# A change to a kernel

A Trainium2 kernel in Tile. Each change is traced through the code before it is run; then its result is given, and at the end why.

## The inputs

From the reference program:

~~~python
D_MODEL = 2048
BATCH = 1
SEQ = 256
DEPTH = 1
GRID_W = 64
CTX_LEN = 256
N_MIXERS = 2
S5_GROUP = 16
S5_GROUPS = D_MODEL // S5_GROUP
S5_STATE = 64
S5_DT_MIN = 0.001
S5_DT_MAX = 0.1
HG_HEADS = 16
HG_DK = D_MODEL // HG_HEADS
HG_DV = D_MODEL // HG_HEADS
HG_CHUNK = 32
MLP_HIDDEN = 4 * D_MODEL
NORM_EPS = 1e-6
kernel_name = "hybrid_s5_hgrn2_prefix_dit"
_drawn_inputs = setup_inputs
def setup_inputs(seed: int = 0) -> dict:
    key = jax.random.key(seed)
    ks = iter(jax.random.split(key, 32))
    d = D_MODEL
    n_s5 = (DEPTH + N_MIXERS - 1) // N_MIXERS
    n_hg = DEPTH // N_MIXERS
    f32 = jnp.float32
    def nrm(shape, scale):
        return scale * jax.random.normal(next(ks), shape, f32)
    def gain(shape):
        return 1.0 + 0.05 * jax.random.normal(next(ks), shape, f32)
    return {
        "x": nrm((BATCH, SEQ, d), 1.0),
        "c": nrm((BATCH, d), 1.0),
        "ctx": nrm((BATCH, CTX_LEN, d), 1.0),
        "c_ctx": nrm((d,), 1.0),
        "w_mod": nrm((DEPTH, d, 6 * d), 0.5 * d ** -0.5),
        "b_mod": nrm((DEPTH, 6 * d), 0.02),
        "norm_mix_pre": gain((DEPTH, d)),
        "norm_mix_post": gain((DEPTH, d)),
        "norm_mlp_pre": gain((DEPTH, d)),
        "norm_mlp_post": gain((DEPTH, d)),
        "w_mlp_in": nrm((DEPTH, d, MLP_HIDDEN), d ** -0.5),
        "w_mlp_out": nrm((DEPTH, MLP_HIDDEN, d), MLP_HIDDEN ** -0.5),
        "s5_a_re": -0.5 + nrm((n_s5, 2, S5_GROUPS, S5_STATE), 0.01),
        "s5_a_im": math.pi * jnp.arange(S5_STATE, dtype=f32) + nrm((n_s5, 2, S5_GROUPS, S5_STATE), 0.01),
        "s5_log_dt": jax.random.uniform(next(ks), (n_s5, 2, S5_GROUPS), f32,
                                        math.log(S5_DT_MIN), math.log(S5_DT_MAX)),
        "s5_b_re": nrm((n_s5, 2, S5_GROUPS, S5_STATE, S5_GROUP), (2 * S5_GROUP) ** -0.5),
        "s5_b_im": nrm((n_s5, 2, S5_GROUPS, S5_STATE, S5_GROUP), (2 * S5_GROUP) ** -0.5),
        "s5_c_re": nrm((n_s5, 2, S5_GROUPS, S5_GROUP, S5_STATE), S5_STATE ** -0.5),
        "s5_c_im": nrm((n_s5, 2, S5_GROUPS, S5_GROUP, S5_STATE), S5_STATE ** -0.5),
        "s5_d": nrm((n_s5, d), 1.0),
        "s5_w_glu": nrm((n_s5, d, 2 * d), d ** -0.5),
        "hg_w_in": nrm((n_hg, d, 5 * d), d ** -0.5),
        "hg_lb_raw": nrm((2, n_hg, HG_HEADS * HG_DK), 0.1),
        "hg_o_norm": gain((n_hg, d)),
        "hg_w_out": nrm((n_hg, d, d), d ** -0.5),
    }
def setup_inputs(seed=0):
    import zlib
    import numpy as np
    out = dict(_drawn_inputs(seed))
    spreads = {}
    factors = {'ctx': 95.424,
     'c_ctx': 166.944,
     'norm_mix_pre': 3.328,
     'norm_mix_post': 3.592,
     'norm_mlp_pre': 3.552,
     'norm_mlp_post': 3.723,
     's5_a_re': 200.0,
     's5_a_im': 4.012,
     's5_log_dt': 4.585,
     's5_b_re': 4.807,
     's5_b_im': 4.799,
     's5_c_re': 4.79,
     's5_c_im': 4.796}
    for name, (base, spread) in spreads.items():
        noise = np.random.default_rng([zlib.crc32(name.encode()), seed]).standard_normal(out[name].shape)
        drawn = base * np.exp(spread * noise) if base else spread * noise
        out[name] = __import__('jax').numpy.asarray(drawn.astype(out[name].dtype))
    for name, factor in factors.items():
        out[name] = (out[name] * factor).astype(out[name].dtype)
    return out
~~~

## The kernel

This version passes the check below. Parts that the changes do not touch are left out, as marked.

~~~python
import math
from contextlib import ExitStack
import concourse.bass as bass
import concourse.tile as tile
from concourse import mybir
from concourse._compat import with_exitstack
F32 = mybir.dt.float32
F32R = mybir.dt.float32r
AF = mybir.ActivationFunctionType
ALU = mybir.AluOpType
PSUM = bass.MemoryType.PSUM
D = 2048
T = 256
G = 128
H = 16
P = 64
L = 8
C = T // L
HID = 4 * D
KT = D // 128
NQ = 4
GQ = G // NQ
BQ = GQ // 8
EPS = 1e-6
RAWBUFS = 3
UNITS = (6, 6, 4)
PI = math.pi
MAGIC = 12582912.0
SIN_LIM = 3.1415925
TWO_PI = (6.28125, 1.9350051879882812e-3, 3.019915981956753e-7)
class Done(Exception):
    pass
class Plan:
    def __init__(self, start):
        self.free = dict(start)
        self.tasks = []
        self.rings = {}
    def ring(self, name, slots):
        self.rings[name] = ([], sorted(slots), [])
    def add(self, eng, dur, fn, after=(), prio=0, take=(), give=(), lag=0.25):
        t = dict(eng=eng, dur=dur, fn=fn, prio=prio, take=take, give=give, lag=lag, n=len(self.tasks), ready=0.0, kids=[], wait=0)
        for a in after:
            p, l = a if isinstance(a, tuple) else (a, None)
            if l is None:
                l = (0.0 if eng == "PE" else 0.13) if p["eng"] == eng and eng != "SP" else p["lag"]
            p["kids"].append((t, l))
            t["wait"] += 1
        for r in take:
            self.rings[r][2].append(t)
        self.tasks.append(t)
        return t
    def run(self, verbose=None, dry=False):
        cand = {e: [] for e in self.free}
        for t in self.tasks:
# ... lines 55 to 91 left out
def body(tc, nc, I, O, dbg=None):
    ctx = ExitStack()
    with ctx:
        _body(ctx, tc, nc, I, O, dbg or {})
def _body(ctx, tc, nc, I, O, dbg):
    V, S, A, PE, GP = nc.vector, nc.sync, nc.scalar, nc.tensor, nc.gpsimd
    ctx.enter_context(tc.manual_schedule())
    def tt(eng, out, a, b, op):
        eng.tensor_tensor(out=out, in0=a, in1=b, op=op)
    mark = dbg.get("mark", lambda l: None)
    def act(out, in_, f=AF.Copy, **kw):
        A.activation(out=out, in_=in_, func=f, **kw)
    const = ctx.enter_context(tc.tile_pool(name="const", bufs=1))
    rawp = ctx.enter_context(tc.tile_pool(name="raw", bufs=1))
    RB = RAWBUFS
    ident = const.tile([128, 128], F32, name="ident")
    selh = const.tile([128, 128], F32, name="selh")
    m8 = const.tile([128, 8], F32, name="m8")
    sel4 = const.tile([128, 4], F32, name="sel4")
    cst = const.tile([128, 2 * KT + 30], F32, name="cst")
    epst = const.tile([128, 1], F32, name="epst")
    bcol = const.tile([128, 3, 16], F32, name="bcol")
    evg = const.tile([128, 512], F32, name="evg")
    shc = const.tile([128, 4, 4], F32, name="shc")
# ... lines 116 to 120 left out
    def kitem(kind, kt):
        return (("k", kind, kt), I["wk"][kt * 128:(kt + 1) * 128, (kind - 2) * D:(kind - 1) * D], [128, D])
# ... lines 123 to 141 left out
    if limit:
        items = [it for it in items if it[0][0] in limit]
    order = {it[0]: n for n, it in enumerate(items)}
    def load_to(n):
        while nload[0] < min(n, len(items)):
            key, src, shape = items[nload[0]]
            t = rawp.tile([128, 2048], F32, tag="raw", bufs=RB, name="raw")
# ... lines 149 to 157 left out
    def take(key):
        load_to(order[key] + 1)
        return loaded.pop(key)
    def done(key):
        load_to(order[key] + 1 + RB)
    pzt = ExitStack()
    zt = pzt.enter_context(tc.tile_pool(name="zt", bufs=1, side="right"))
    xz = [zt.tile([128, 2048], F32, name=f"xz{q}") for q in range(NQ)]
    NB = G // 8
    unit_of, first_of = [], []
    for n, nb in enumerate(UNITS):
        first_of.append(len(unit_of))
        unit_of += [n] * nb
    GUM = max(UNITS) * 8
    p1 = ExitStack()
    with p1:
        sb = p1.enter_context(tc.tile_pool(name="s5", bufs=1))
        pp = p1.enter_context(tc.tile_pool(name="ps5", bufs=1, space=PSUM))
        def pst(tag, bufs, name=None):
            return pp.tile([128, 512], F32, tag=tag, bufs=bufs, name=name or tag)
        Qr = sb.tile([128, NB, L, 8], F32, name="Qr")
        Qi = sb.tile([128, NB, L, 8], F32, name="Qi")
        Pr = sb.tile([128, NB, L, 8], F32, name="Pr")
        Pn = sb.tile([128, NB, L, 8], F32, name="Pn")
        ARS = sb.tile([128, 5, 2, 2, G], F32, name="ARS")
        rb = sb.tile([128, 3, G], F32, name="rb")
        rs = sb.tile([128, 64], F32, name="rs")
        dd = sb.tile([64, 32, H], F32, name="dd")
        vecs = {}
        nbg = [0]
        bct = {}
        def load_bc(n, b):
            bct[n, b] = sb.tile([128, 2, 8, H], F32, tag="bc" + n, bufs=2, name="bc" + n)
            S.dma_start(bct[n, b].rearrange("p r g h -> p r (g h)"), I["bc"][b, 0 if n == "b" else 1])
        pre = ExitStack()
        sq = pre.enter_context(tc.tile_pool(name="pre", bufs=1))
        are = sq.tile([128, G], F32, name="are")
        aim = sq.tile([128, G], F32, name="aim")
        ldt = sq.tile([128, G], F32, name="ldt")
        cc = sq.tile([128, KT, 2], F32, name="cc")
        m16 = sq.tile([64, H], F32, name="m16")
        dcol = sq.tile([64, 32], F32, name="dcol")
        selr = sq.tile([128, 128], F32, name="selr")
        sels = sq.tile([128, 32], F32, name="sels")
# ... lines 202 to 204 left out
        S.dma_start(cc, I["cond"])
        S.dma_start(sels, I["sels"])
        for q in range(NQ):
            S.dma_start(xz[q].rearrange("p (g i c) -> p g i c", g=GQ, i=2), I["xs"][:, q * GQ:(q + 1) * GQ])
        for n in "bsc":
            load_bc(n, 0)
        S.dma_start(ident, I["ident"])
        S.dma_start(selr, I["selr"])
        load_to(RB)
        for dst, src in ((m8, "m8"), (selh, "selh"), (rb, "rb"), (m16, "m16"), (dcol, "dcol"), (bcol, "bcol"), (sel4, "sel4")):
            S.dma_start(dst, I[src])
        V.memset(cst, 0.0)
        V.memset(epst, EPS)
        def tmp(name, shape=None):
            return sq.tile(shape or [128, G], F32, name=name)
# ... lines 220 to 223 left out
        V.tensor_tensor(out=xr, in0=are, in1=dt, op=ALU.mult)
        V.tensor_tensor(out=xi, in0=aim, in1=dt, op=ALU.mult)
        th, ex = tmp("th"), tmp("ex")
        act(th, xr, AF.Tanh, scale=0.5)
        act(ex, xr, AF.Exp)
        nr = tmp("nr")
        V.tensor_scalar(out=nr, in0=xi, scalar1=1.0 / (2 * PI), scalar2=MAGIC, op0=ALU.mult, op1=ALU.add)
        V.tensor_scalar(out=nr, in0=nr, scalar1=-MAGIC, scalar2=None, op0=ALU.add)
        for k in TWO_PI:
            V.scalar_tensor_tensor(out=xi, in0=nr, scalar=-k, in1=xi, op0=ALU.mult, op1=ALU.add)
        V.tensor_scalar(out=xi, in0=xi, scalar1=SIN_LIM, scalar2=-SIN_LIM, op0=ALU.min, op1=ALU.max)
        sn, sh = tmp("sn"), tmp("sh")
        act(sn, xi, AF.Sin)
        act(sh, xi, AF.Sin, scale=0.5)
        act(cst[:, 0:2 * KT], cc.rearrange("p k i -> p (k i)"), AF.Silu)
        mark('rms')
        ssum = pst("tr", 2, "ssum")
        for q in range(NQ):
            for b in range(BQ):
                s2 = sq.tile([128, 512], F32, tag="s2", bufs=6, name="s2")
# ... lines 244 to 247 left out
        V.scalar_tensor_tensor(out=e1, in0=ex, scalar=1.0, in1=th, op0=ALU.add, op1=ALU.mult)
        V.tensor_scalar(out=ep_, in0=e1, scalar1=1.0, scalar2=None, op0=ALU.add)
        V.tensor_tensor(out=sh, in0=sh, in1=sh, op=ALU.mult)
        V.tensor_tensor(out=sh, in0=sh, in1=ep_, op=ALU.mult)
        V.scalar_tensor_tensor(out=nre, in0=sh, scalar=-2.0, in1=e1, op0=ALU.mult, op1=ALU.add)
        li = tmp("li")
        V.tensor_tensor(out=li, in0=ep_, in1=sn, op=ALU.mult)
# ... lines 255 to 257 left out
        def g8(a):
            return a.rearrange("p (b g) -> p b g", g=8)
        V.tensor_scalar(out=pr[:, :, 0], in0=g8(nre), scalar1=1.0, scalar2=None, op0=ALU.add)
        V.tensor_copy(pi[:, :, 0], g8(li))
        def cmul(eng, o, a, b, conj=False):
            n = o[0].shape
            t = cm[eng][:, :, 0] if len(n) == 3 else cm[eng][:, :, :n[2]]
            tt(eng, o[0], a[0], b[0], ALU.mult)
            tt(eng, t, a[1], b[1], ALU.mult)
            tt(eng, o[0], o[0], t, ALU.add if conj else ALU.subtract)
            tt(eng, o[1], a[1], b[0], ALU.mult)
            tt(eng, t, a[0], b[1], ALU.mult)
            tt(eng, o[1], o[1], t, ALU.subtract if conj else ALU.add)
        def at(z, j):
            return z[0][:, :, j], z[1][:, :, j]
        def span(z, i, j):
            return z[0][:, :, i:j], z[1][:, :, i:j]
        def rept(z, j, n):
            return tuple(w[:, :, j:j + 1].to_broadcast([128, NB, n, 8]) for w in z)
        p_, q_ = (pr, pi), (qr, qi)
        cmul(V, at(p_, 1), at(p_, 0), at(p_, 0))
        cmul(V, at(p_, 3), at(p_, 1), at(p_, 1))
        cmul(GP, at(p_, 2), at(p_, 0), at(p_, 1))
        cmul(GP, span(p_, 4, 8), span(p_, 0, 4), rept(p_, 3, 4))
        den, t0, t1 = tmp("den"), tmp("t0"), tmp("t1")
        V.tensor_tensor(out=den, in0=are, in1=are, op=ALU.mult)
        V.tensor_tensor(out=t0, in0=aim, in1=aim, op=ALU.mult)
        V.tensor_tensor(out=den, in0=den, in1=t0, op=ALU.add)
        V.reciprocal(out=den, in_=den)
        V.tensor_tensor(out=t0, in0=nre, in1=are, op=ALU.mult)
        V.tensor_tensor(out=t1, in0=li, in1=aim, op=ALU.mult)
        V.tensor_tensor(out=t0, in0=t0, in1=t1, op=ALU.add)
        V.tensor_tensor(out=qr[:, :, 0], in0=g8(t0), in1=g8(den), op=ALU.mult)
        V.tensor_tensor(out=t0, in0=li, in1=are, op=ALU.mult)
        V.tensor_tensor(out=t1, in0=nre, in1=aim, op=ALU.mult)
        V.tensor_tensor(out=t0, in0=t1, in1=t0, op=ALU.subtract)
        V.tensor_tensor(out=qi[:, :, 0], in0=g8(t0), in1=g8(den), op=ALU.mult)
        cmul(V, at(q_, 1), at(q_, 0), at(p_, 0), True)
        cmul(V, span(q_, 2, 4), span(q_, 0, 2), rept(p_, 1, 2), True)
        cmul(V, span(q_, 4, 8), span(q_, 0, 4), rept(p_, 3, 4), True)
        for dst, src in ((Qr, qr), (Qi, qi)):
            act(dst[0:64], src[0:64, :, ::-1])
            act(dst[64:128], src[64:128])
        sr = sq.tile([128, 64], F32, name="sr")
        V.tensor_reduce(out=sr, in_=ssum.rearrange("p (a b) -> p b a", a=8), axis=mybir.AxisListType.X, op=ALU.add)
        sr2 = pst("tr", 2, "sr2")
        PE.matmul(sr2[:, :64], selr, sr, start=True, stop=True)
        act(rs, sr2[:, :64], AF.Sqrt, scale=1.0 / D, bias=epst)
        sqr = [tmp(f"sq{n}") for n in range(3)]
        for m in range(5):
            ar, ai = ARS[:, m, 0], ARS[:, m, 1]
# ... lines 309 to 318 left out
            V.tensor_scalar(out=ai[:, 0], in0=ai[:, 1], scalar1=-1.0, scalar2=None, op0=ALU.mult)
        V.reciprocal(out=rs, in_=rs)
        for dst, src, sg_ in ((Pr, pr, 1.0), (Pn, pi, -1.0)):
            act(dst[0:64], src[0:64], scale=sg_)
            act(dst[64:128], src[64:128, :, ::-1], scale=sg_)
        tt(GP, dd, dcol.unsqueeze(2).to_broadcast([64, 32, H]), m16.unsqueeze(1).to_broadcast([64, 32, H]), ALU.mult)
        pre.close()
        lp_ = p1.enter_context(tc.tile_pool(name="lp", bufs=1))
        wk = p1.enter_context(tc.tile_pool(name="wk", bufs=1))
        drp = p1.enter_context(tc.tile_pool(name="drp", bufs=1, space=bass.MemoryType.DRAM))
        sk = wk.tile([128, L, 4, H], F32, name="sk")
        cbd = [wk.tile([128, 8, 2, 32], F32, name=f"cbd{n}") for n in range(2)]
        for t in cbd:
            GP.memset(t, 0.0)
        plan = Plan(dbg.get("start", {"DVE": 29.0, "ACT": 33.0, "Pool": 30.0, "PE": 29.0, "SP": 26.0}))
        add = plan.add
        for name, cap in (("ada", 1), ("ev", 1), ("bcb", 2), ("bcs", 2), ("bcc", 2), ("s1e", 2), ("s2e", 1), ("sd", 1), ("cbd", 2),
                          ("k1", 1), ("e", 2), ("et", 2), ("tr", 2), ("st", 2), ("v", 2), ("yv", 1), ("sk", 1), ("W", 1), ("it", 1),
                          ("ctx", 1), ("lat", 2), ("dx", 4), ("sp", 2), ("z", 1), ("t", 1)):
            plan.ring(name, [0.0] * cap)
        plan.ring("raw", [])
        plan.rings["bcb"][1].pop(), plan.rings["bcs"][1].pop(), plan.rings["bcc"][1].pop()
        def dve(n):
            return (n * 1.04 + 66) / 1e3
        PR = dict(ada=1, T=2, st=3, V=1, W=2, om=0, E=10, D=5, D0=30, gate=0, sums="Pool", spsum="Pool")
        PR.update(dbg.get("pr", {}))
        SE = V if PR["sums"] == "DVE" else GP
        SPE = V if PR["spsum"] == "DVE" else GP
# ... lines 347 to 353 left out
        def a_mm(q, i):
            mark(f"ada a{q} {i}")
            w = take(("a", q, i))
            if i == 0:
                adab["a"] = pst("ada", 1)
            for e in range(2):
                kt = 2 * i + e
                for j in range(4):
                    PE.matmul(adab["a"][32 * j:32 * j + 32, :256], cst[:, 2 * kt:2 * kt + 32],
                              w[:, e, j // 2, (j % 2) * 256:(j % 2) * 256 + 256], start=(kt == 0), stop=(kt == KT - 1))
        def k_mm(kind, kt):
            mark(f"ada k{kind} {kt}")
            w = take(("k", kind, kt))
            if kt == 0:
                adab["k"] = pst("ada", 1)
            for j in range(4):
                PE.matmul(adab["k"][32 * j:32 * j + 32, :], cst[:, 2 * kt:2 * kt + 32], w[:, j * 512:(j + 1) * 512],
                          start=(kt == 0), stop=(kt == KT - 1))
        def vec_ev(q):
            mark(f"vec {q}")
            adab["ev"] = sb.tile([128, 256], F32, tag="ev", bufs=1, name="ev")
            act(adab["ev"], adab["a"][:, :256])
        def vec_tr(q):
            mark(f"vec {q}")
            adab["vp"] = pst("ada", 1, "vp")
            for k in range(2):
                PE.transpose(adab["vp"][:, k * 128:k * 128 + 128], adab["ev"][:, k * 128:k * 128 + 128], ident)
        def vec_mask(q):
            mark(f"vec {q}")
            adab["r2"] = r2 = sb.tile([128, 2, 2, 2, 2, 8], F32, tag="r2", bufs=1, name="r2")
            tv = adab["vp"][:, :256].rearrange("p (c k j i) -> p k i j c", c=2, k=2, j=2)
            for k in range(2):
                for i2 in range(2):
                    V.tensor_tensor(out=r2[:, k, i2], in0=tv[:, k, i2].unsqueeze(3).to_broadcast([128, 2, 2, 8]),
                                    in1=m8.unsqueeze(1).unsqueeze(1).to_broadcast([128, 2, 2, 8]), op=ALU.mult)
        def vec_sel(q):
            mark(f"vec {q}")
            PE.matmul(adab["vp"][:, 256:384], selh, adab["r2"].rearrange("p k i j c g -> p (k i j c g)"), start=True, stop=True)
        def vec_fin(q):
            mark(f"vec {q}")
            vec = sb.tile([128, 2, GQ, 2], F32, tag="vec", bufs=2, name="vec")
            ov = adab["vp"][:, 256:384].rearrange("p (k i g) -> p k g i", k=2, i=2)
            bq = rb[:, :, q * GQ:(q + 1) * GQ].unsqueeze(3)
            for k in range(2):
                V.tensor_tensor(out=vec[:, k], in0=ov[:, k], in1=bq[:, k].to_broadcast([128, GQ, 2]), op=ALU.add)
            V.scalar_tensor_tensor(out=vec[:, 1], in0=vec[:, 1], scalar=1.0,
                                   in1=bq[:, 2].to_broadcast([128, GQ, 2]), op0=ALU.add, op1=ALU.mult)
            vecs[q] = vec
        def row_ev():
            mark("row")
            act(evg, adab["k"])
        def col_mm():
            mark("col")
            adab["cp"] = pst("ada", 1, "cp")
            for m in range(4):
                PE.matmul(adab["cp"][:, m * 4:m * 4 + 4], evg[:, m * 128:(m + 1) * 128], sel4, start=True, stop=True)
        def col_fin():
            mark("col")
            V.tensor_tensor(out=shc.rearrange("p m j -> p (m j)"), in0=adab["cp"][:, :16], in1=bcol[:, 0], op=ALU.add)
# ... lines 413 to 434 left out
        ut = {}
        def xn_blk(b):
            mark(f"xn {b}")
            x = xz[b // BQ].rearrange("p (g c) -> p g c", g=GQ)[:, (b % BQ) * 8:(b % BQ) * 8 + 8]
            tt(GP, x, x, rs.unsqueeze(1).to_broadcast([128, 8, 64]), ALU.mult)
        def u_blk(b, eng):
            mark(f"u {b}")
            q, g0 = b // BQ, (b % BQ) * 8
            x = xz[q].rearrange("p (a c) -> p a c", c=C)[:, 2 * g0:2 * g0 + 16]
            for k, op in ((1, ALU.mult), (0, ALU.add)):
                v = vecs[q][:, k].rearrange("p g i -> p (g i)")[:, 2 * g0:2 * g0 + 16].unsqueeze(2).to_broadcast([128, 16, C])
                tt(eng, x, x, v, op)
        for b in range(NB):
            t = add("Pool", 1.13, lambda b=b: xn_blk(b), prio=3 + b)
            on_v = b < 2
            ut[b] = add("DVE" if on_v else "Pool", 1.2 if on_v else 2.3, lambda b=b, e=V if on_v else GP: u_blk(b, e), [t, vect[b // BQ]],
                        prio=0 if on_v else 2 + b)
        est, ett, bcl = {}, {}, {}
# ... lines 453 to 455 left out
        def e_sums(b):
            mark(f"E {b}")
            Bv = bct.pop(("b", b))
            s1 = ew.tile([128, L, 8], F32, tag="s1e", bufs=2, name="s1e")
            tt(SE, s1, Qr[:, b], Qi[:, b], ALU.add)
            s2 = ew.tile([128, 2, 8, H], F32, tag="s2e", bufs=1, name="s2e")
            tt(SE, s2[:, 0], Bv[:, 0], Bv[:, 1], ALU.add)
            tt(SE, s2[:, 1], Bv[:, 0], Bv[:, 1], ALU.subtract)
            est[b] = Bv, s1, s2
        def c_diag(b):
            mark(f"cbd {b}")
            Cv = bct.pop(("s", b))
            act(cbd[b % 2][0:64, :, :, 0:H], Cv[0:64].rearrange("p r g h -> p g r h"))
            act(cbd[b % 2][64:128, :, :, H:], Cv[64:128].rearrange("p r g h -> p g r h"))
        def e_op(b, hf, k):
# ... lines 471 to 474 left out
            if k == 0:
                est[b, hf] = (ew.tile([128, 4, L, H], F32, tag="k1e", bufs=1, name="k1"),
                              ew.tile([128, 2, 4, L, H], F32, tag="e", bufs=2, name="e"))
# ... lines 478 to 483 left out
        def e_tr(b, hf, r):
            mark(f"T {b}{hf}")
            e = est[b, hf][1]
            est["ps"] = pst("tr", 2)
            for gi in range(4):
                PE.transpose(est["ps"][:, gi * 128:(gi + 1) * 128], e[:, r, gi].rearrange("p s h -> p (s h)"), ident)
            est["ps", b, hf, r] = est["ps"]
        def e_ev(b, hf, r):
            mark(f"T {b}{hf}")
            if r == 0:
                ett[b, hf] = ew.tile([128, 4, 2, 128], F32, tag="et", bufs=2, name="et")
            act(ett[b, hf][:, :, r, :], est.pop(("ps", b, hf, r)).rearrange("p (g c) -> p g c", g=4))
        def strip(b, hf):
            mark(f"strip {b}{hf}")
            e = est[b, hf][1]
            est["st", b, hf] = st = pst("st", 2)
            for j in range(4):
                for r in range(2):
                    PE.matmul(st[32 * j:32 * j + 32, :128], cbd[b % 2][:, hf * 4 + j, r], e[:, r, j].rearrange("p s h -> p (s h)"),
                              start=(r == 0), stop=(r == 1))
        def strip_ev(b, hf):
            mark(f"strip {b}{hf}")
            lp = 2 * (b % 2) + hf
            act(sk[:, :, lp], est.pop(("st", b, hf))[:, :128].rearrange("p (s h) -> p s h", h=H))
        wst, wdt = {}, {}
        def w_tr(b2, hs):
            mark(f"W {b2}")
            wst["ps", b2, hs] = ps = pst("st", 2, "wps")
            for si in range(4):
                s = hs * 4 + si
                PE.transpose(ps[:64, si * 128:si * 128 + 128], sk[:, s].rearrange("p l h -> p (l h)"), ident)
        def w_view(b2, hs):
            return wst["ps", b2, hs][:64].rearrange("p (s j f h) -> p f j s h", s=4, j=4, f=2)
        def w_ev(b2, hs):
            mark(f"W {b2}")
            v = w_view(b2, hs)
            if hs == 0:
                wst[b2] = W = wk.tile([64, 4, 15, H], F32, tag="W", bufs=1, name="W")
                act(W[:, :, 14:10:-1], v[:, 0])
                act(W[:, :, 7:3:-1], v[:, 1])
            else:
                W = wst[b2]
                act(W[:, :, 10:7:-1], v[:, 0, :, 0:3])
                act(W[:, :, 3::-1], v[:, 1])
        def w_diag(b2):
            mark(f"W {b2}")
            W = wst[b2]
            V.tensor_tensor(out=W[:, :, 7], in0=w_view(b2, 1)[:, 0, :, 3], in1=W[:, :, 7], op=ALU.add)
            V.tensor_tensor(out=W[:, :, 7], in0=dd[:, b2 * 4:b2 * 4 + 4], in1=W[:, :, 7], op=ALU.add)
        def w_out(b2):
            mark(f"W {b2}")
            wdt[b2] = wd = drp.tile([H, 16, 240], F32, tag="wd", bufs=8, name="wd")
            for lp in range(4):
                S.dma_start(wd[:, lp * 4:lp * 4 + 4], wst[b2][16 * lp:16 * lp + 16].rearrange("p j t h -> p j (t h)"))
        itab = {}
        def load_it(b2):
            mark(f"it {b2}")
            itab[b2] = it = lp_.tile([128, 16, 128], F32, tag="it", bufs=1, name="it")
            for s in range(L):
                S.dma_start(it[16 * s:16 * s + 16], wdt[b2][:, :, (7 - s) * H:(7 - s) * H + 128])
        vst = {}
        def views(un):
            return tuple(w[:, :C * 16 * UNITS[un]].rearrange("p (k r g) -> p k r g", k=C, r=2) for w in vst[un])
        def v_mm(b, hf):
            mark(f"V {b}{hf}")
            q = b // BQ
            u = xz[q].rearrange("p (g i c) -> p g i c", g=GQ, i=2)
            et = ett.pop((b, hf))
            vst["ps", b, hf] = ps = pst("v", 2)
            pv = ps.rearrange("p (g r k) -> p g r k", g=4, r=2)
            for gi in range(4):
                ug = u[:, (b % BQ) * 8 + hf * 4 + gi]
                for d, uu in ((0, ug[:, ::-1, :]), (1, ug[:, ::-1, ::-1])):
                    for r in range(2):
                        PE.matmul(pv[64 * d:64 * d + 64, gi, r, :], et[:, gi, r, 64 * d:64 * d + 64], uu, start=True, stop=True)
        def v_ev(b, hf):
            mark(f"V {b}{hf}")
            un = unit_of[b]
            if b == first_of[un] and hf == 0:
                vst[un] = (lp_.tile([128, C * 2 * GUM], F32, tag="ctx", bufs=1, name="ctx"),
                           lp_.tile([128, C * 2 * GUM], F32, tag="lat", bufs=2, name="lat"))
            cx, lt = views(un)
            pv = vst.pop(("ps", b, hf)).rearrange("p (g r k) -> p k r g", g=4, r=2)
            gu = (b - first_of[un]) * 8 + hf * 4
            act(cx[:, :, :, gu:gu + 4], pv[:, 0:32])
            act(lt[:, 1:, :, gu:gu + 4], pv[:, 32:63])
        def step_op(un, k, n, m, prev, cur, out):
# ... lines 571 to 573 left out
            if k == 0:
                vst["t"] = wk.tile([128, 4 * 4 * GUM], F32, tag="t", bufs=1, name="t")
            tv = vst["t"][:, :n * 4 * gu].rearrange("p (n k r g) -> p n k r g", n=n, k=2, r=2)
            if k == 0 and n == 1:
                V.tensor_tensor(out=tv[:, 0], in0=ARS[:, m, :, :, gs], in1=prev[:, 0].unsqueeze(1).to_broadcast([128, 2, 2, gu]), op=ALU.mult)
            elif k == 0:
                w = [128, n, 2, 2, gu]
                V.tensor_tensor(out=tv, in0=ARS[:, m, :, :, gs].unsqueeze(1).to_broadcast(w), in1=prev.unsqueeze(2).to_broadcast(w), op=ALU.mult)
            elif k == 1:
                V.tensor_tensor(out=cur, in0=cur, in1=tv[:, :, 0], op=ALU.add)
            else:
                V.tensor_tensor(out=out, in0=cur, in1=tv[:, :, 1, ::-1], op=ALU.add)
        def steps(un, n, m, sel, t, last=False):
            gu = UNITS[un] * 8
            for k in range(3):
                give = (("t",) if k == 2 else ()) + (("ctx",) if last and k == 2 else ())
                t = [add("DVE", dve(n * gu * (4 if k == 0 else 2)), lambda k=k: step_op(un, k, n, m, *sel()), t, prio=0, give=give, take=('t',) if k == 0 else (), lag=0.13)]
            return t
        dst_, dtab, spt, yb = {}, {}, {}, {}
        def d_sums(b):
            mark(f"D {b}")
            Cv = bct.pop(("c", b))
            s1 = wk.tile([128, L, 8], F32, tag="s1d", bufs=1, name="s1d")
            tt(SE, s1, Pr[:, b], Pn[:, b], ALU.subtract)
            s2 = wk.tile([128, 2, 8, H], F32, tag="s2d", bufs=1, name="s2d")
            tt(SE, s2[:, 0], Cv[:, 0], Cv[:, 1], ALU.add)
            tt(SE, s2[:, 1], Cv[:, 1], Cv[:, 0], ALU.subtract)
            dst_[b] = Cv, s1, s2
        def d_op(b, hf, f):
            mark(f"D {b}{hf}")
            Cv, s1, s2 = dst_[b]
            hs = slice(hf * 4, hf * 4 + 4)
            n = [128, L, 4, H]
            if f == 0:
                dtab[b, hf] = wk.tile([128, 3, L, 4, H], F32, tag="dx", bufs=4, name="dx")
            p, c = ((s1, Cv[:, 0]), (Pn[:, b], s2[:, 0]), (Pr[:, b], s2[:, 1]))[f]
            tt(V, dtab[b, hf][:, f], p[:, :, hs].unsqueeze(3).to_broadcast(n), c[:, hs].unsqueeze(1).to_broadcast(n), ALU.mult)
        def sp_copy(b):
            mark(f"sp {b}")
            un = unit_of[b]
            lt = views(un)[1]
            gu = (b - first_of[un]) * 8
            spt[b] = sp = lp_.tile([128, 3, 8, C], F32, tag="sp", bufs=2, name="sp")
            act(sp[0:64, 0:2], lt[0:64, :, :, gu:gu + 8].rearrange("p c r g -> p r g c"))
            act(sp[64:128, 0:2], lt[64:128, ::-1, :, gu:gu + 8].rearrange("p c r g -> p r g c"))
        def sp_sum(b):
            mark(f"sp {b}")
            tt(SPE, spt[b][:, 2], spt[b][:, 0], spt[b][:, 1], ALU.add)
        def out_mm(b):
            mark(f"out {b}")
            b2, w = divmod(b, 2)
            sp, it = spt.pop(b), itab[b2]
            if w == 0:
                yb[b2] = pst("yv", 1, "y")
            u = xz[b // BQ].rearrange("p (g i c) -> p g i c", g=GQ, i=2)
            yv = yb[b2][:, 256 * w:256 * w + 256].rearrange("p (t e h) -> p t e h", e=2, h=H)
            for gi in range(8):
                j, e = divmod(gi, 2)
                o = yv[32 * j:32 * j + 32, :, e, :]
                dx = dtab[b, gi // 4]
                PE.matmul(o, u[:, (b % BQ) * 8 + gi, 0, :], it[:, w * 8 + gi, :].rearrange("p (t h) -> p t h", h=H), start=True, stop=False)
                for f, k in ((0, 2), (1, 0), (2, 1)):
                    PE.matmul(o, sp[:, k, gi, :], dx[:, f, :, gi % 4, :], start=False, stop=(f == 2))
        def gelu(b2):
            mark(f"z {b2}")
            yb["z", b2] = wk.tile([128, 512], F32, tag="z", bufs=1, name="z")
            act(yb["z", b2], yb[b2], AF.Gelu_apprx_tanh)
        def z_tr(b2):
            mark(f"z {b2}")
            u = xz[b2 // 2].rearrange("p (g i c) -> p g i c", g=GQ, i=2)
            V.transpose(out=u[:, (b2 % 2) * 16:(b2 % 2) * 16 + 16, 1, :], in_=yb["z", b2].rearrange("p (t c) -> p t c", c=32))
        epl = ExitStack()
        ew = epl.enter_context(tc.tile_pool(name="ew", bufs=1))
        itt, evt = {}, {}
        for b in range(NB):
# ... lines 649 to 653 left out
            for hf in range(2):
# ... lines 655 to 661 left out
                for r in range(2):
                    tps.append(add("PE", 0.45, lambda b=b, h=hf, r=r: e_tr(b, h, r), [o[3 + r]] + tps, prio=PR["T"], take=("tr",)))
                    evs.append(add("ACT", 0.52, lambda b=b, h=hf, r=r: e_ev(b, h, r), [tps[r]] + [(x, 0.0) for x in evs], prio=0,
                                   take=("et",) if r == 0 else (), give=("tr",)))
                sm = add("PE", 0.55, lambda b=b, h=hf: strip(b, h), [o[4], cb] + tps, prio=PR["st"], take=("st",), give=("e",) + (("cbd",) if hf else ()))
                lp = 2 * (b % 2) + hf
# ... lines 668 to 691 left out
                        def sel(un=un, m=m, a=lo + i * st, e=lo + i * st + (n - 1) * st + 1, st=st):
                            cx, lt = views(un)
                            cur = cx[:, a + (1 << m):e + (1 << m):st]
                            return cx[:, a:e:st], cur, lt[:, 0:1] if m == 4 else cur
                        t = steps(un, n, m, sel, t, m == 4)
                for k in range(1, C):
                    def sel(un=un, k=k):
                        lt = views(un)[1]
                        return lt[:, k - 1:k], lt[:, k:k + 1], lt[:, k:k + 1]
# ... lines 701 to 727 left out
    keep = ctx.enter_context(tc.tile_pool(name="keep", bufs=1, reuse_waits="tile"))
    whl = ctx.enter_context(tc.tile_pool(name="whl", bufs=1, reuse_waits="tile"))
    xn = [keep.tile([128, D], F32, name=f"xn{t}") for t in range(2)]
    G2 = keep.tile([128, D], F32, name="G2")
    sc2 = keep.tile([128, 4, 4], F32, name="sc2")
    ones = keep.tile([128, 128], F32, name="ones")
    st = keep.tile([128, 2, 16], F32, name="st")
    rsd = keep.tile([128, 2, 4], F32, name="rsd")
    V.memset(ones, 1.0)
    def split(key, lo_eng=V):
        mark(f"split {key[0]}")
        w = take(key)
        hi = whl.tile([128, 2048], F32R, tag="hi", bufs=2, name="hi")
        lo = whl.tile([128, 2048], F32R, tag="lo", bufs=2, name="lo")
        w = w if len(w.shape) == 2 else (w.rearrange("p a b -> p (a b)") if len(w.shape) == 3 else w.rearrange("p a b c -> p (a b c)"))
        act(hi, w)
        tt(lo_eng, lo, w, hi.bitcast(F32), ALU.subtract)
        done(key)
        return hi, lo
    def ahead(keys, split=split):
        nxt = split(keys[0])
        for n in range(len(keys)):
            cur, nxt = nxt, split(keys[n + 1]) if n + 1 < len(keys) else None
            yield keys[n], cur
    def acc_item(key, acc):
        mark("acc")
        kt = key[2]
        w = take(key)
        if kt == 0:
            V.tensor_scalar(out=acc, in0=w, scalar1=cst[:, 0:1], scalar2=None, op0=ALU.mult)
        else:
            V.scalar_tensor_tensor(out=acc, in0=w, scalar=cst[:, 2 * kt:2 * kt + 1], in1=acc, op0=ALU.mult, op1=ALU.add)
        done(key)
    def rstd(t, dst, n):
        V.tensor_reduce(out=dst, in_=st[:, t, 0:n], axis=mybir.AxisListType.X, op=ALU.add)
        act(dst, dst, AF.Sqrt, scale=1.0 / D, bias=epst)
        V.reciprocal(out=dst, in_=dst)
    p2 = ExitStack()
    with p2:
        gl = p2.enter_context(tc.tile_pool(name="glu", bufs=1, reuse_waits="tile"))
        pg = p2.enter_context(tc.tile_pool(name="psg", bufs=1, space=PSUM, reuse_waits="tile"))
        zh = gl.tile([128, KT, T], F32R, name="zh")
        zl = gl.tile([128, KT, T], F32R, name="zl")
        yg = [gl.tile([128, D], F32, name=f"yg{t}") for t in range(2)]
        G1 = gl.tile([128, D], F32, name="G1")
        acc = gl.tile([128, D], F32, name="acc")
        mark("zsplit")
        for q in range(NQ):
            z = xz[q].rearrange("p (g i c) -> p g i c", g=GQ, i=2)[:, :, 1, :]
            h_ = zh[:, q * BQ:(q + 1) * BQ].rearrange("p b (t c) -> p (b t) c", c=32)
            l_ = zl[:, q * BQ:(q + 1) * BQ].rearrange("p b (t c) -> p (b t) c", c=32)
            act(h_, z)
            V.tensor_tensor(out=l_, in0=z, in1=h_.bitcast(F32), op=ALU.subtract)
        for t in range(2):
            S.dma_start(xn[t], I["xn"][t])
        def gate(dst, kind, rows):
            for j in range(4):
                sl = slice(j * 512, (j + 1) * 512)
                bg_ = gl.tile([128, 2, 512], F32, tag="bg", bufs=1, name="bg")
                S.dma_start(bg_, I["gate"][kind][:, sl].unsqueeze(0).to_broadcast([128, 2, 512]))
                ps = pg.tile([128, 512], F32, tag=f"gl{j}", bufs=2, name="gps")
                rows(ps, j, sl)
                V.tensor_tensor(out=dst[:, sl], in0=ps, in1=bg_[:, 0], op=ALU.add)
                V.tensor_tensor(out=dst[:, sl], in0=dst[:, sl], in1=bg_[:, 1], op=ALU.mult)
        gs = ahead([("g", ps, i) for ps in range(4) for i in range(KT // 2)])
        for ps in range(4):
            bank = [pg.tile([128, 512], F32, tag=f"gl{k}", bufs=2, name=f"gl{k}") for k in range(4)]
            for i in range(KT // 2):
                _, (hi, lo) = next(gs)
                mark(f"glu {ps}")
                for e in range(2):
                    kt = 2 * i + e
                    f, l = kt == 0, kt == KT - 1
                    for t in range(2):
                        zz = slice(t * 128, t * 128 + 128)
                        for k in range(2):
                            wv = slice((2 * e + k) * 512, (2 * e + k + 1) * 512)
                            PE.matmul(bank[2 * t + k], zh[:, kt, zz], hi[:, wv], start=f, stop=False)
                        for k in range(2):
                            wv = slice((2 * e + k) * 512, (2 * e + k + 1) * 512)
# ... lines 808 to 818 left out
            for t in range(2):
                sg = gl.tile([128, 512], F32, tag="sg", bufs=2, name="sg")
# ... lines 821 to 827 left out
        h2pool = h2p.enter_context(tc.tile_pool(name="h2", bufs=1, side="right", reuse_waits="tile"))
        h2h = h2pool.tile([128, KT, T], F32R, name="h2h")
        h2l = h2pool.tile([128, KT, T], F32R, name="h2l")
        cp = pg.tile([128, 512], F32, tag="gl0", bufs=2, name="cp")
# ... lines 832 to 834 left out
        V.tensor_tensor(out=sc2.rearrange("p m j -> p j m"), in0=cp[:, 0:32:2].rearrange("p (j m) -> p j m", m=4),
                        in1=bcol[:, 1].rearrange("p (m j) -> p j m", j=4), op=ALU.add)
        V.scalar_tensor_tensor(out=s2f, in0=s2f, scalar=1.0, in1=bcol[:, 2], op0=ALU.add, op1=ALU.mult)
# ... lines 838 to 844 left out
        for kt in range(KT):
            j, m = divmod(kt, 4)
            tp = pg.tile([128, 512], F32, tag=f"gl{1 + kt % 3}", bufs=2, name="tp")
            for t in range(2):
                PE.transpose(tp[:, t * 128:t * 128 + 128], yg[t][:, kt * 128:kt * 128 + 128], ident)
            hf = gl.tile([128, T], F32, tag="hf", bufs=2, name="hf")
# ... lines 851 to 853 left out
    pz = ctx.enter_context(tc.tile_pool(name="psm", bufs=1, space=PSUM, reuse_waits="tile"))
    ml = ctx.enter_context(tc.tile_pool(name="mlp", bufs=1, reuse_waits="tile"))
    hid = ml.tile([128, HID // 128, T], F32, name="hid")
    pacc = ExitStack()
    with pacc:
        pa = pacc.enter_context(tc.tile_pool(name="pacc", bufs=1, reuse_waits="tile"))
        acc = pa.tile([128, D], F32, name="acc2")
        for (_, nt), (hi, lo) in ahead([("1", n) for n in range(HID // 128)]):
            mark("mlp1")
            hi, lo = (a.rearrange("p (k n) -> p k n", k=KT) for a in (hi, lo))
            ps = pz.tile([128, 512], F32, tag="m1", bufs=3, name="m1")[:, :T]
# ... lines 865 to 868 left out
            r = pa.tile([128, T], F32, tag="r", bufs=2, name="r")
# ... lines 870 to 874 left out
        for j in range(4):
            sl = slice(j * 512, (j + 1) * 512)
            bg_ = pa.tile([128, 2, 512], F32, tag="bg", bufs=1, name="bg2")
            S.dma_start(bg_, I["gate"][1][:, sl].unsqueeze(0).to_broadcast([128, 2, 512]))
            ps = pz.tile([128, 512], F32, tag="m1", bufs=3, name="gps2")
# ... lines 880 to 883 left out
    mo = ctx.enter_context(tc.tile_pool(name="mo", bufs=1, reuse_waits="tile"))
    og = [mo.tile([128, D], F32, name=f"og{t}") for t in range(2)]
    def w2_item(nh, i):
        w = split(("2", nh, i))
        hh = mo.tile([128, 2, T], F32R, tag="hh", bufs=2, name="hh")
        hl = mo.tile([128, 2, T], F32R, tag="hl", bufs=2, name="hl")
        act(hh, hid[:, 2 * i:2 * i + 2])
        V.tensor_tensor(out=hl, in0=hid[:, 2 * i:2 * i + 2], in1=hh.bitcast(F32), op=ALU.subtract)
        return w + (hh, hl)
    ws = ahead([(nh, i) for nh in range(2) for i in range(HID // 256)], lambda k: w2_item(*k))
    for nh in range(2):
        bank = [pz.tile([128, 512], F32, tag=f"o{k}", bufs=1, name=f"o{k}") for k in range(4)]
        for i in range(HID // 256):
            _, (hi, lo, hh, hl) = next(ws)
            mark("mlp2")
            for e in range(2):
                f, l = i == 0 and e == 0, i == HID // 256 - 1 and e == 1
                for t in range(2):
                    zz = slice(t * 128, t * 128 + 128)
                    for a, w, ff, ll in ((hh, hi, f, False), (hh, lo, False, False), (hl, hi, False, l)):
                        for k in range(2):
                            PE.matmul(bank[2 * t + k], a[:, e, zz], w[:, e * 1024 + k * 512:e * 1024 + k * 512 + 512], start=ff, stop=ll)
        mark("oev")
        for t in range(2):
            for k in range(2):
                sl = slice(nh * 1024 + k * 512, nh * 1024 + k * 512 + 512)
                n = nh * 2 + k
                jk = mo.tile([128, 512], F32, tag="jk", bufs=2, name="jk")
# ... lines 912 to 921 left out
def layout(inp):
    import numpy as np
    f = {k: np.asarray(v) for k, v in inp.items()}
    ca = np.ascontiguousarray
    def sg(a):
        return a[0].reshape(C, L, G, H).transpose(1, 3, 2, 0).reshape(128, G, C)
    o = {}
    o["xs"] = ca(np.stack([sg(f["x"]), sg(f["ctx"])], axis=2))
    o["a_re"] = ca(f["s5_a_re"][0].transpose(0, 2, 1).reshape(128, G))
    o["a_im"] = ca(f["s5_a_im"][0].transpose(0, 2, 1).reshape(128, G))
    o["log_dt"] = ca(np.repeat(f["s5_log_dt"][0], P, axis=0))
    br, bi = (f[k][0].transpose(0, 2, 1, 3).reshape(128, G, H) for k in ("s5_b_re", "s5_b_im"))
    cr, ci = (f[k][0].transpose(0, 3, 1, 2).reshape(128, G, H) for k in ("s5_c_re", "s5_c_im"))
    o["bc"] = ca(np.stack([br, bi, cr, ci], axis=1).reshape(128, 2, 2, 16, 8 * H).transpose(3, 1, 0, 2, 4))
    o["cond"] = ca(np.stack([f["c"][0].reshape(KT, 128).T, f["c_ctx"].reshape(KT, 128).T], axis=2))
    d = f["s5_d"][0].reshape(8, 4, 4, H).transpose(1, 3, 0, 2)
    o["dcol"] = ca(d.reshape(64, 32))
    bm = f["b_mod"][0].reshape(6, D)
    rb = np.stack([bm[0], bm[1], f["norm_mix_pre"][0]], axis=0).reshape(3, G, H).transpose(2, 0, 1)
    o["rb"] = ca(np.tile(rb, (L, 1, 1)))
    bc = np.stack([bm[3], bm[4], f["norm_mlp_pre"][0]], axis=0).reshape(3, 4, 4, 128)
    o["bcol"] = ca(bc.transpose(3, 0, 2, 1).reshape(128, 3, 16))
    o["gate"] = ca(np.stack([bm[2], f["norm_mix_post"][0], bm[5], f["norm_mlp_post"][0]]).reshape(2, 2, D))
    o["xn"] = ca(f["x"][0].reshape(C, 2, 4, D).transpose(1, 2, 0, 3).reshape(2, 128, D))
    wm = f["w_mod"][0]
    o["wa"] = ca(wm[:, :2 * D].reshape(KT // 2, 2, 128, 2, NQ, 512).transpose(4, 0, 2, 1, 3, 5))
    o["wk"] = ca(wm[:, 2 * D:])
    o["wg"] = ca(f["s5_w_glu"][0].reshape(KT // 2, 2, 128, 2, 4, 512).transpose(4, 0, 2, 1, 3, 5))
    o["w1"] = ca(f["w_mlp_in"][0].reshape(KT, 128, HID // 128, 128).transpose(2, 1, 0, 3))
    o["w2"] = ca(f["w_mlp_out"][0])
    r = np.arange(128)
    o["ident"] = np.eye(128, dtype=np.float32)
    o["sels"] = ((r[:, None] // H == np.arange(32)[None, :])).astype(np.float32)
    o["selr"] = (r[:, None] % 32 == r[None, :] // H).astype(np.float32)
    o["selh"] = (r[:, None] % H == r[None, :] % H).astype(np.float32)
    o["m8"] = (r[:, None] // H == np.arange(8)[None, :]).astype(np.float32)
    o["m16"] = (r[:64, None] % H == np.arange(H)[None, :]).astype(np.float32)
    o["sel4"] = (r[:, None] == 32 * np.arange(4)[None, :]).astype(np.float32)
    return o
def unlayout(o):
    import numpy as np
    return np.ascontiguousarray(o.reshape(2, 4, C, D).transpose(2, 0, 1, 3).reshape(1, T, D))
def kernel(**inputs):
    import numpy as np
    import concourse.bacc as bacc
    from concourse.bass_utils import run_bass_kernel_spmd
    arrays = layout(inputs)
    nc = bacc.Bacc("TRN2", target_bir_lowering=False, num_devices=1)
    I = {k: nc.dram_tensor(k, a.shape, mybir.dt.from_np(a.dtype), kind="ExternalInput").ap() for k, a in arrays.items()}
    O = {"out": nc.dram_tensor("out_0_dram", (2, 128, D), F32, kind="ExternalOutput").ap()}
    with tile.TileContext(nc) as tc:
        body(tc, nc, I, O)
    r = run_bass_kernel_spmd(nc, [arrays], core_ids=[0])
    return unlayout(r.results[0]["out_0_dram"])
~~~

## The check

Each version is built for the chip and then run in the instruction-level simulator with its race detector on. The run must end, and the outputs must be finite and agree with the reference within bounds. A version can fail by a data race, a semaphore race, a deadlock, NaN or inf, wrong values, a read of memory that it has not written, or a refusal by the build. The simulator fills memory that was never written with NaN and refuses most reads of bytes that still belong to an earlier tile. Tile gives a tile its slot at its first write; tiles of one tag take their slots in the order in which the code first writes them, while other ready work may be reordered; a deadlock over slots is found when the kernel is built.

## Change 1, to the kernel above

~~~diff
--- before.py
+++ after.py
@@ -163,6 +163,7 @@
     pzt = ExitStack()
     zt = pzt.enter_context(tc.tile_pool(name="zt", bufs=1, side="right"))
     xz = [zt.tile([128, 2048], F32, name=f"xz{q}") for q in range(NQ)]
+    xv = [t.rearrange("p (i g c) -> p i g c", i=2, c=C) for t in xz]
     NB = G // 8
     unit_of, first_of = [], []
     for n, nb in enumerate(UNITS):
@@ -205,7 +206,7 @@
         S.dma_start(cc, I["cond"])
         S.dma_start(sels, I["sels"])
         for q in range(NQ):
-            S.dma_start(xz[q].rearrange("p (g i c) -> p g i c", g=GQ, i=2), I["xs"][:, q * GQ:(q + 1) * GQ])
+            S.dma_start(xz[q], I["xs"][q])
         for n in "bsc":
             load_bc(n, 0)
         S.dma_start(ident, I["ident"])
@@ -298,10 +299,11 @@
         for dst, src in ((Qr, qr), (Qi, qi)):
             act(dst[0:64], src[0:64, :, ::-1])
             act(dst[64:128], src[64:128])
-        sr = sq.tile([128, 64], F32, name="sr")
-        V.tensor_reduce(out=sr, in_=ssum.rearrange("p (a b) -> p b a", a=8), axis=mybir.AxisListType.X, op=ALU.add)
+        sr = sq.tile([128, C], F32, name="sr")
+        V.tensor_reduce(out=sr, in_=ssum.rearrange("p (a b) -> p b a", b=C), axis=mybir.AxisListType.X, op=ALU.add)
         sr2 = pst("tr", 2, "sr2")
-        PE.matmul(sr2[:, :64], selr, sr, start=True, stop=True)
+        for i in range(2):
+            PE.matmul(sr2[:, C * i:C * i + C], selr[64 * i:64 * i + 64], sr[64 * i:64 * i + 64], start=True, stop=True)
         act(rs, sr2[:, :64], AF.Sqrt, scale=1.0 / D, bias=epst)
         sqr = [tmp(f"sq{n}") for n in range(3)]
         for m in range(5):
@@ -435,14 +437,14 @@
         ut = {}
         def xn_blk(b):
             mark(f"xn {b}")
-            x = xz[b // BQ].rearrange("p (g c) -> p g c", g=GQ)[:, (b % BQ) * 8:(b % BQ) * 8 + 8]
-            tt(GP, x, x, rs.unsqueeze(1).to_broadcast([128, 8, 64]), ALU.mult)
+            x = xv[b // BQ][:, :, (b % BQ) * 8:(b % BQ) * 8 + 8]
+            tt(GP, x, x, rs.rearrange("p (i c) -> p i c", i=2).unsqueeze(2).to_broadcast([128, 2, 8, C]), ALU.mult)
         def u_blk(b, eng):
             mark(f"u {b}")
             q, g0 = b // BQ, (b % BQ) * 8
-            x = xz[q].rearrange("p (a c) -> p a c", c=C)[:, 2 * g0:2 * g0 + 16]
+            x = xv[q][:, :, g0:g0 + 8]
             for k, op in ((1, ALU.mult), (0, ALU.add)):
-                v = vecs[q][:, k].rearrange("p g i -> p (g i)")[:, 2 * g0:2 * g0 + 16].unsqueeze(2).to_broadcast([128, 16, C])
+                v = vecs[q][:, k].rearrange("p g i -> p i g")[:, :, g0:g0 + 8].unsqueeze(3).to_broadcast([128, 2, 8, C])
                 tt(eng, x, x, v, op)
         for b in range(NB):
             t = add("Pool", 1.13, lambda b=b: xn_blk(b), prio=3 + b)
@@ -547,12 +549,11 @@
         def v_mm(b, hf):
             mark(f"V {b}{hf}")
             q = b // BQ
-            u = xz[q].rearrange("p (g i c) -> p g i c", g=GQ, i=2)
             et = ett.pop((b, hf))
             vst["ps", b, hf] = ps = pst("v", 2)
             pv = ps.rearrange("p (g r k) -> p g r k", g=4, r=2)
             for gi in range(4):
-                ug = u[:, (b % BQ) * 8 + hf * 4 + gi]
+                ug = xv[q][:, :, (b % BQ) * 8 + hf * 4 + gi]
                 for d, uu in ((0, ug[:, ::-1, :]), (1, ug[:, ::-1, ::-1])):
                     for r in range(2):
                         PE.matmul(pv[64 * d:64 * d + 64, gi, r, :], et[:, gi, r, 64 * d:64 * d + 64], uu, start=True, stop=True)
@@ -625,13 +626,12 @@
             sp, it = spt.pop(b), itab[b2]
             if w == 0:
                 yb[b2] = pst("yv", 1, "y")
-            u = xz[b // BQ].rearrange("p (g i c) -> p g i c", g=GQ, i=2)
             yv = yb[b2][:, 256 * w:256 * w + 256].rearrange("p (t e h) -> p t e h", e=2, h=H)
             for gi in range(8):
                 j, e = divmod(gi, 2)
                 o = yv[32 * j:32 * j + 32, :, e, :]
                 dx = dtab[b, gi // 4]
-                PE.matmul(o, u[:, (b % BQ) * 8 + gi, 0, :], it[:, w * 8 + gi, :].rearrange("p (t h) -> p t h", h=H), start=True, stop=False)
+                PE.matmul(o, xv[b // BQ][:, 0, (b % BQ) * 8 + gi], it[:, w * 8 + gi, :].rearrange("p (t h) -> p t h", h=H), start=True, stop=False)
                 for f, k in ((0, 2), (1, 0), (2, 1)):
                     PE.matmul(o, sp[:, k, gi, :], dx[:, f, :, gi % 4, :], start=False, stop=(f == 2))
         def gelu(b2):
@@ -640,8 +640,7 @@
             act(yb["z", b2], yb[b2], AF.Gelu_apprx_tanh)
         def z_tr(b2):
             mark(f"z {b2}")
-            u = xz[b2 // 2].rearrange("p (g i c) -> p g i c", g=GQ, i=2)
-            V.transpose(out=u[:, (b2 % 2) * 16:(b2 % 2) * 16 + 16, 1, :], in_=yb["z", b2].rearrange("p (t c) -> p t c", c=32))
+            V.transpose(out=xv[b2 // 2][:, 1, (b2 % 2) * 16:(b2 % 2) * 16 + 16], in_=yb["z", b2].rearrange("p (t c) -> p t c", c=32))
         epl = ExitStack()
         ew = epl.enter_context(tc.tile_pool(name="ew", bufs=1))
         itt, evt = {}, {}
@@ -773,7 +772,7 @@
         acc = gl.tile([128, D], F32, name="acc")
         mark("zsplit")
         for q in range(NQ):
-            z = xz[q].rearrange("p (g i c) -> p g i c", g=GQ, i=2)[:, :, 1, :]
+            z = xv[q][:, 1]
             h_ = zh[:, q * BQ:(q + 1) * BQ].rearrange("p b (t c) -> p (b t) c", c=32)
             l_ = zl[:, q * BQ:(q + 1) * BQ].rearrange("p b (t c) -> p (b t) c", c=32)
             act(h_, z)
@@ -926,7 +925,7 @@
     def sg(a):
         return a[0].reshape(C, L, G, H).transpose(1, 3, 2, 0).reshape(128, G, C)
     o = {}
-    o["xs"] = ca(np.stack([sg(f["x"]), sg(f["ctx"])], axis=2))
+    o["xs"] = ca(np.stack([sg(f["x"]), sg(f["ctx"])], axis=1).reshape(128, 2, NQ, GQ * C).transpose(2, 0, 1, 3).reshape(NQ, 128, 2048))
     o["a_re"] = ca(f["s5_a_re"][0].transpose(0, 2, 1).reshape(128, G))
     o["a_im"] = ca(f["s5_a_im"][0].transpose(0, 2, 1).reshape(128, G))
     o["log_dt"] = ca(np.repeat(f["s5_log_dt"][0], P, axis=0))
~~~

### Trace

1. The hunks in order.
- H1: new view `xv[q]` = `xz[q]` as (i, g, c), shape [128, 2, 32, 32]. The old order was (g, i, c).
- H2: the load of `xz[q]` becomes a flat copy of `I["xs"][q]`.
- H3: `sr` shrinks to [128, 32] and the reduce over `ssum` uses b=32, so a=16. `sr2` (tag "tr", one PSUM tile) is written by two 64-partition matmuls instead of one.
- H4: `xn_blk` and `u_blk` use `xv`, with operands [128, 2, 8, 32].
- H5: `v_mm` takes `ug` from `xv`.
- H6: the stationary operand in `out_mm`.
- H7: the destination of `z_tr`.
- H8: the `zsplit` source.
- H9: host layout of `xs`.

2. H9 and H2. `sg` gives [128, G=128, C=32]. Stacking on axis 1 gives [128, 2, 128, 32]. The reshape to (128, 2, 4, 1024) splits g into q and 32 groups. The transpose gives (q, p, i, g·c), then (4, 128, 2048). Element (i, g, c) of `xz[q]` sits at column 1024i + 32g + c, which is the `xv` order. Each DMA fills all 2048 columns on 128 partitions, so every later read of `xz` finds written bytes.

3. H3, what `ssum` holds. The loop `for q ... for b in range(BQ)` takes `s2` [128, 512]; its body, lines 244 to 247, is left out and the diff leaves it alone. The printed constants fix the old reading:
- The old reduce `"p (a b) -> p b a", a=8` treats 512 columns as 8 groups × 64 (i, c).
- That matches block b as columns 512b..512b+511 of the old `xz[q]`.
- `sels` is [128, 32] with `r // H == arange(32)`: partition (s, h) goes to column s; columns 8 to 31 are zero.
- `selr[r, r'] = (r % 32 == r' // H)` adds rows s, 32+s, 64+s, 96+s.

These constants fit four quadrants of `ssum` whose rows s are added together.

4. Do the new blocks fit the new reduce? A 512-column block of the new layout holds:
- b=0: columns 0 to 511, i=0, g 0 to 15.
- b=1: i=0, g 16 to 31.
- b=2: i=1, g 0 to 15.
- b=3: columns 1536 to 2047, i=1, g 16 to 31.

Each block is 16 groups × 32, which agrees with a=16, b=32. The new matmuls sum partitions 0 to 63 for i=0 and 64 to 127 for i=1. That is right if quadrant b of `ssum` holds block b summed over q. If the quadrant were indexed by q, x and ctx would mix and the values would be wrong. The deciding lines are left out, so this stays open.

5. H3, the two matmuls on TensorE.
- i=0: `lhsT` = `selr[0:64]`, `rhs` = `sr[0:64]`, output `sr2[:, 0:32]`, bytes 0 to 127 of each partition.
- i=1: `lhsT` = `selr[64:128]`, `rhs` = `sr[64:128]`, output `sr2[:, 32:64]`, bytes 128 to 255.

Are the operands legal? The Trainium skill, "TensorE: Matmul & The Clock Gate", says the row position comes from the partition where both operands start, at 0, 32, 64 or 96. Both start at 0, then both at 64, and the output starts at partition 0. The slices are right too: rows 64+s and 96+s of `selr` select s for output partition r' with r'//16 = s.

6. Does the second `start=True` spoil the first result? It clears the written-bits of the bank, not the data. Each matmul is a complete group on its own columns, and nothing accumulates afterwards. Columns 0 to 63 are all written before `act(rs, sr2[:, :64], ...)` reads them.

7. Do the two writes conflict in the bank? `sr2` is [128, 512] fp32, 2048 bytes per partition, exactly one bank. Both matmuls have M=128, so both write all four quadrants of that bank. The first runs on array rows 0 to 63 and the second on rows 64 to 127: different row tiles.

The Trainium skill, "PSUM — Partial Sum Buffer", states that different row tiles may not access one bank at the same time and that software must synchronise them. It records error 1004 for two such writes into one bank and quadrant at four or more fp32 columns, and each write here has 32.

What orders the pair? They are adjacent on the PE queue with nothing between. The second reads nothing the first writes, and its columns are disjoint. Tile gives two TensorE instructions on one bank queue order only. Matmuls start and end in program order, but those in distinct row groups run concurrently, a few nanoseconds apart. Both inputs come from the single `tensor_reduce` into `sr`, so both are ready at once. No printed line puts a wait between them. The old single matmul used all 128 rows and had no such neighbour. This is a bank conflict on every schedule.

8. H4. `x` = `xv[q][:, :, g0:g0+8]` has steps 1024, 32, 1: three free dims. For b=0 it covers columns 0 to 255 and 1024 to 1279; for b=6, q=1, g 16 to 23; for b=15, q=3, columns 768 to 1023 and 1792 to 2047. `rs` columns are 32i + c, as the new matmuls write them, broadcast over g. `vec[:, k]` is [128, 32, 2] (g, i), viewed as (i, g), sliced to 8 groups and broadcast over c. All operands are in SBUF, as GpSimd needs. Shapes agree at [128, 2, 8, 32].

9. H5. `ug` is [128, 2, 32], i step 1024. `ug[:, ::-1, :]` starts at column 1024 + 32g with step −1024, inside the 2048-element row and far below the 16-bit step limit. The order is ctx then x, 64 columns, as before. K is 128 here, so no row tiles arise.

10. H6 and H7. `xv[q][:, 0, g]` is [128, 32], the x half of group g. `z_tr` writes i=1, 16 groups: columns 1024 to 1535 for even b2, 1536 to 2047 for odd. These are the same logical elements as before, and their earlier readers (`u_blk`, `v_mm`) touch the same tile, so Tile tracks the write after read. The destination is now one contiguous run of 512.

11. H8. `xv[q][:, 1]` is [128, 32, 32] against `h_` as (b t)=32, c=32. Two `z_tr` calls per q cover g 0 to 31. No tile grows, so space needs no sum.

12. Weighing. The layout change is consistent at every printed user of `xz`. Step 4 leaves a possible value fault that depends on lines left out, and it would show only at the final comparison. The conflict of step 7 follows from printed lines, does not depend on the schedule, and is met early, in the RMS preamble. A refusal at build time is possible if the builder checks row tiles against banks; the Trainium skill does not say that it does. The forecast is a PSUM bank conflict between the two `sr2` matmuls.

Verdict before the run: it fails with a data race (chance of passing: 27 in 100).

### Result

The version failed with a data race.

~~~text
PsumBankConflict: PSUM bank conflict (core 0): PE WRITE(sr2_288) and the earlier PE WRITE(sr2_288) both use PSUM bank 1, partitions 0-31, and nothing orders them: the earlier instruction is PE instruction #17 and engine PE is only synchronized with PE instructions through #16. PSUM collision: two Tensor Engine matmuls from different row tiles (stationary operands at SBUF partitions 0 and 64, tiling mode 64x128) write the same PSUM bank quadrant (partitions 0-127 and 0-127) without ordering. The PE array runs different row tiles of one tiling mode concurrently; on trn2 this is NRT error 1004 (PSUM_COLLISION) at 4 or more fp32 columns per matmul and silently wrong sums at 1-2 columns.
Prior Instruction I-289 :  PE Matmult wait:S[DVE_49]>=61 out=[dt.float32@sr2_288_set:[[512, 128], [1, 32]]] in=[dt.float32@sr_286_set:[[32, 64], [1, 32]], dt.float32@selr_102_set:[[128, 64], [1, 128]]] start_tensor_calc=True stop_tensor_calc=True tile_size=(64, 128) tile_position=(0, 0) 
Current Instruction I-290 :  PE Matmult out=[dt.float32@sr2_288_set+32:[[512, 128], [1, 32]]] in=[dt.float32@sr_286_set+2048:[[32, 64], [1, 32]], dt.float32@selr_102_set+8192:[[128, 64], [1, 128]]] start_tensor_calc=True stop_tensor_calc=True tile_size=(64, 128) tile_position=(64, 0)  update:S[PE_49]+=2
~~~

## Trying a fix

Step 7 found this: instructions I-289 and I-290 are the two `sr2` matmuls, in row tiles at partitions 0 and 64, both writing PSUM bank 1 with nothing ordering them. Each needs its own PSUM tile, which keeps the 64-partition sums.

~~~diff
--- before.py
+++ after.py
@@ -302,8 +302,8 @@
         sr = sq.tile([128, C], F32, name="sr")
         V.tensor_reduce(out=sr, in_=ssum.rearrange("p (a b) -> p b a", b=C), axis=mybir.AxisListType.X, op=ALU.add)
-        sr2 = pst("tr", 2, "sr2")
         for i in range(2):
-            PE.matmul(sr2[:, C * i:C * i + C], selr[64 * i:64 * i + 64], sr[64 * i:64 * i + 64], start=True, stop=True)
-        act(rs, sr2[:, :64], AF.Sqrt, scale=1.0 / D, bias=epst)
+            sr2 = pst("tr", 2, "sr2")
+            PE.matmul(sr2[:, :C], selr[64 * i:64 * i + 64], sr[64 * i:64 * i + 64], start=True, stop=True)
+            act(rs[:, C * i:C * i + C], sr2[:, :C], AF.Sqrt, scale=1.0 / D, bias=epst)
         sqr = [tmp(f"sq{n}") for n in range(3)]
         for m in range(5):
~~~

The row tiles now write different banks. Tag "tr" keeps two slots: the first tile takes the free one, the second reuses that of `ssum`, whose last printed reader is the reduce both matmuls already need. PSUM does not grow, and the two activations fill all 64 columns of `rs`. The main risk is step 4: if the left-out lines index the quadrants of `ssum` by `q`, the values come out wrong. That seems less likely than not. Chance of passing: 85 in 100.

The patched version passed the check.

The run confirms that the conflict is gone and that the values agree; it was a simulator run, not one on a chip. The patch cures the fault: each row tile writes its own bank, and the 64-partition sums stay. It adds no wait between the matmuls beyond the slot reuse, whose reduce both need anyway, and gives up only the single Sqrt, now two. The forecast's worry over step 4 did not come true.

## Why change 1 failed

The rule is in the Trainium skill, "PSUM — Partial Sum Buffer": different row tiles may not write one bank and quadrant at once, and disjoint columns do not help. Before the change a single matmul over all 128 rows wrote `sr2`, so no such pair existed.

A chip would be harmed: that page records error 1004 from four fp32 columns upward, and each write has 32 (not run on a chip).

The trace in hindsight. Step 7 decided it and holds.

Steps 3 and 4 rested on the left-out body that fills `ssum`. Step 4's doubt, that quadrants indexed by q would mix x and ctx, is settled: the patched version keeps the b=`C` reduce and the 64-row slices of `selr` and `sr`, and its values agree with the reference in the simulator. Step 12's doubt about a refusal at build time is settled too: the kernel was built, and the conflict was reported in the run.

To carry over. When a change puts matmuls into different row tiles, as by splitting a 128-row matmul, check whether their outputs land in the same PSUM bank and quadrant with no wait between them. Disjoint columns and program order on TensorE do not separate different row tiles of one tiling mode; separate PSUM tiles do, and so does a wait for the first matmul's completion before the second.
